# A change to a kernel

A Trainium2 kernel in Tile. Each change is traced through the code before it is run; then its result is given, and at the end why.

## The inputs

From the reference program:

~~~python
D_MODEL = 1024
BATCH = 1
SEQ = 1024
DEPTH = 1
HGRN_EXPAND = 128
HGRN_WIDTH = D_MODEL
HGRN_HEADS = HGRN_WIDTH // HGRN_EXPAND
HGRN_HEAD_V = HGRN_WIDTH // HGRN_HEADS
HGRN_CHUNK = 16
POOL_WINDOWS = (2, 4, 8, 16)
POOL_GROUPS = len(POOL_WINDOWS)
POOL_WIDTH = D_MODEL
POOL_GROUP_DIM = POOL_WIDTH // POOL_GROUPS
D_FF = 4 * D_MODEL
IN_COLS = 4 * HGRN_WIDTH + POOL_WIDTH + 2 * D_MODEL
DEEPNORM_ALPHA = (2.0 * DEPTH) ** 0.25
DEEPNORM_BETA = (8.0 * DEPTH) ** -0.25
LN_EPS = 1e-5
RMS_EPS = 1e-6
kernel_name = "hgrn2_multiscale_pool_gated_hybrid_deepnorm"
_drawn_inputs = setup_inputs
def setup_inputs(seed: int = 0) -> dict:
    key = jax.random.key(seed)
    ks = jax.random.split(key, 15)
    f32 = jnp.float32
    nrm = lambda k, s: jax.random.normal(k, s, f32)
    return {
        "x": nrm(ks[0], (BATCH, SEQ, D_MODEL)),
        "w_in": nrm(ks[1], (DEPTH, D_MODEL, IN_COLS)) * D_MODEL ** -0.5,
        "lb_logits": nrm(ks[2], (DEPTH + 1, HGRN_WIDTH)) * 0.5,
        "hgrn_norm_g": 1.0 + 0.05 * nrm(ks[3], (DEPTH, HGRN_WIDTH)),
        "w_a": nrm(ks[4], (DEPTH, HGRN_WIDTH, D_MODEL)) * HGRN_WIDTH ** -0.5,
        "w_pool": nrm(ks[5], (DEPTH, POOL_GROUPS, POOL_GROUP_DIM, POOL_GROUP_DIM)) * POOL_GROUP_DIM ** -0.5,
        "pool_scale": 1.0 + 0.05 * nrm(ks[6], (DEPTH, POOL_WIDTH)),
        "w_out": nrm(ks[7], (DEPTH, D_MODEL, D_MODEL)) * (D_MODEL ** -0.5) * DEEPNORM_BETA,
        "ln1_g": 1.0 + 0.05 * nrm(ks[8], (DEPTH, D_MODEL)),
        "ln1_b": 0.02 * nrm(ks[9], (DEPTH, D_MODEL)),
        "w_up": nrm(ks[10], (DEPTH, D_MODEL, D_FF)) * D_MODEL ** -0.5,
        "w_down": nrm(ks[11], (DEPTH, D_FF, D_MODEL)) * (D_FF ** -0.5) * DEEPNORM_BETA,
        "ln2_g": 1.0 + 0.05 * nrm(ks[12], (DEPTH, D_MODEL)),
        "ln2_b": 0.02 * nrm(ks[13], (DEPTH, D_MODEL)),
    }
def setup_inputs(seed=0):
    import zlib
    import numpy as np
    out = dict(_drawn_inputs(seed))
    spreads = {}
    factors = {'lb_logits': 6.24, 'hgrn_norm_g': 8.0, 'pool_scale': 4.593, 'ln1_b': 2.727, 'ln2_b': 2.755}
    for name, (base, spread) in spreads.items():
        noise = np.random.default_rng([zlib.crc32(name.encode()), seed]).standard_normal(out[name].shape)
        drawn = base * np.exp(spread * noise) if base else spread * noise
        out[name] = __import__('jax').numpy.asarray(drawn.astype(out[name].dtype))
    for name, factor in factors.items():
        out[name] = (out[name] * factor).astype(out[name].dtype)
    return out
~~~

## The kernel

This version passes the check below.

~~~python
import math
from contextlib import ExitStack
import concourse.bass as bass
import concourse.tile as tile
from concourse import mybir
from concourse.masks import make_identity
from concourse._compat import with_exitstack
F32 = mybir.dt.float32
F32R = mybir.dt.float32r
U32 = mybir.dt.uint32
AF = mybir.ActivationFunctionType
ALU = mybir.AluOpType
P = 128
S = 1024
D = 1024
FF = 4096
KT = D // P
HEADS = 8
HALF = 512
CH = HALF // P
SUB = 16
NB = HALF // SUB
HALO = 16
WINDOWS = (2, 4, 8, 16)
ALPHA = 2.0 ** 0.25
LN_EPS = 1e-5
RMS_EPS = 1e-6
QSCALE = float(P) ** -0.5
PSUM = bass.MemoryType.PSUM
@with_exitstack
def tile_hybrid_block(
    ctx: ExitStack,
    tc: tile.TileContext,
    x: bass.AP,
    w_in: bass.AP,
    lb_logits: bass.AP,
    hgrn_norm_g: bass.AP,
    w_a: bass.AP,
    w_pool: bass.AP,
    pool_scale: bass.AP,
    w_out: bass.AP,
    ln1_g: bass.AP,
    ln1_b: bass.AP,
    w_up: bass.AP,
    w_down: bass.AP,
    ln2_g: bass.AP,
    ln2_b: bass.AP,
    out: bass.AP,
):
    nc = tc.nc
    V, A, G, PE = nc.vector, nc.scalar, nc.gpsimd, nc.tensor
    x2, out2 = x[0], out[0]
    w_in, w_a, w_out, w_up, w_down, w_pool = (
        t[0] for t in (w_in, w_a, w_out, w_up, w_down, w_pool)
    )
    const = ctx.enter_context(tc.tile_pool(name="const", bufs=1))
    act = ctx.enter_context(tc.tile_pool(name="act", bufs=44))
    wp = ctx.enter_context(tc.tile_pool(name="wp", bufs=3))
    rows = ctx.enter_context(tc.tile_pool(name="rows", bufs=8))
    pp = ctx.enter_context(tc.tile_pool(name="pp", bufs=4, space=PSUM))
    seq = [0]
    def nm(s):
        seq[0] += 1
        return f"{s}_{seq[0]}"
    def act_tile():
        return act.tile([P, HALF], F32R, tag="act", name=nm("act"))
    def ps_tile(tag="pj", bufs=4):
        return pp.tile([P, HALF], F32, tag=tag, name=nm("ps_" + tag), bufs=bufs)
    def f(t):
        return t.bitcast(F32)
    def load_weight(src, shape, pool=None, tag="", bufs=3):
        n = shape[0] * shape[1]
        pool = pool or wp
        with tc.high_priority():
            raw = wp.tile([P, 1024], F32, tag="raw", name=nm("raw"), bufs=2)
            hi = pool.tile([P, 1024], F32R, tag=tag + "wh", name=nm("wh"), bufs=bufs)
            lo = pool.tile([P, 1024], F32R, tag=tag + "wl", name=nm("wl"), bufs=bufs)
            nc.sync.dma_start(out=raw[:, :n].rearrange("p (a b) -> p a b", b=shape[1]), in_=src)
            A.copy(hi[:, :n], raw[:, :n])
            V.tensor_sub(lo[:, :n], raw[:, :n], f(hi[:, :n]))
        return tuple(t[:, :n].rearrange("p (a b) -> p a b", b=shape[1]) for t in (hi, lo))
    def load_cols(src, c0, kt=KT, ncols=P):
        return load_weight(src[:, c0 : c0 + ncols].rearrange("(k p) c -> p k c", p=P), (kt, ncols))
    def load_rows(src, r0, **kw):
        return load_weight(src[r0 : r0 + P, :].rearrange("p (k c) -> p k c", c=HALF), (2, HALF), **kw)
    def mm3(ps, terms):
        n = len(terms)
        for i, (wh, wl, xh, xl) in enumerate(terms):
            PE.matmul(ps, wh, xh, start=i == 0, stop=False)
            PE.matmul(ps, wh, xl, start=False, stop=False)
            PE.matmul(ps, wl, xh, start=False, stop=i == n - 1)
    def split_act(src):
        hi, lo = act_tile(), act_tile()
        A.copy(hi, src)
        V.tensor_sub(lo, src, f(hi))
        return hi, lo
    ident = const.tile([P, P], F32, name="ident")
    make_identity(nc, ident)
    cmask = const.tile([P, P], F32, name="cmask")
    G.memset(cmask, 1.0)
    G.affine_select(
        out=cmask, in_=cmask, compare_op=ALU.is_ge, fill=0.0, base=0,
        pattern=[[1, P]], channel_multiplier=-1,
    )
    starts = const.tile([P, NB, SUB], F32, name="starts")
    G.memset(starts, 0.0)
    G.memset(starts[:, :, 0:1], 1.0)
    eps_rms = const.tile([P, 1], F32, name="eps_rms")
    G.memset(eps_rms, RMS_EPS)
    eps_ln = const.tile([P, 1], F32, name="eps_ln")
    G.memset(eps_ln, LN_EPS)
    inv_n = const.tile([P, HALO], F32, name="inv_n")
    for i in range(HALO):
        G.memset(inv_n[:, i : i + 1], 1.0 / (i + 1))
    att = [const.tile([P, CH, P], F32, name=f"att{i}") for i in range(2)]
    for t in att:
        G.memset(t, 0.0)
    xh = [[None] * KT for _ in range(2)]
    xl = [[None] * KT for _ in range(2)]
    def split_x(u, rt, th, tl):
        for k in range(KT):
            ps = ps_tile("tr", 2)
            for c in range(CH):
                PE.transpose(ps[:, c * P : (c + 1) * P], rt[c][:, k * P : (k + 1) * P], ident)
            th[u][k], tl[u][k] = split_act(ps)
    for u in range(2):
        rt = []
        for c in range(CH):
            xr = rows.tile([P, D], F32, tag="rows", name=nm("xr"))
            t = u * CH + c
            nc.sync.dma_start(out=xr, in_=x2[t * P : (t + 1) * P, :])
            rt.append(xr)
        split_x(u, rt, xh, xl)
    prm_r = const.tile([32, P], F32, name="prm_r")
    nc.sync.dma_start(out=prm_r[0:16, :], in_=lb_logits.rearrange("l (j p) -> (l j) p", p=P))
    nc.sync.dma_start(out=prm_r[16:24, :], in_=hgrn_norm_g[0].rearrange("(j p) -> j p", p=P))
    nc.sync.dma_start(out=prm_r[24:32, :], in_=pool_scale[0].rearrange("(j p) -> j p", p=P))
    prm = const.tile([P, 32], F32, name="prm")
    ps = ps_tile("tr", 2)
    PE.transpose(ps[:, 0:32], prm_r, ident[0:32, 0:32])
    V.tensor_copy(prm, ps[:, 0:32])
    g_col, pscale = prm[:, 16:24], prm[:, 24:32]
    lb = const.tile([P, 8], F32, name="lb")
    one_lb = const.tile([P, 8], F32, name="one_lb")
    e01 = const.tile([P, 16], F32, name="e01")
    V.tensor_max(lb, prm[:, 0:8], prm[:, 8:16])
    V.tensor_sub(e01[:, 0:8], prm[:, 0:8], lb)
    V.tensor_sub(e01[:, 8:16], prm[:, 8:16], lb)
    A.activation(e01, e01, AF.Exp)
    V.tensor_add(lb, e01[:, 0:8], e01[:, 8:16])
    V.reciprocal(lb, lb)
    V.tensor_mul(lb, lb, e01[:, 0:8])
    V.tensor_scalar(one_lb, lb, -1.0, 1.0, ALU.mult, ALU.add)
    with tc.tile_pool(name="tmp", bufs=1) as tmp:
        def tt(tag, bufs=1):
            return tmp.tile([P, HALF], F32, tag=tag, name=nm(tag), bufs=bufs)
        def tw(tag, bufs=1):
            return tmp.tile([P, HALO + HALF], F32, tag=tag, name=nm(tag), bufs=bufs)
        def small(tag, shape, bufs=2):
            return tmp.tile(shape, F32, tag=tag, name=nm(tag), bufs=bufs)
        def project(c0, evac):
            wh, wl = load_cols(w_in, c0)
            for u in range(2):
                ps = ps_tile()
                mm3(ps, [(wh[:, k], wl[:, k], xh[u][k], xl[u][k]) for k in range(KT)])
                with tc.high_priority():
                    evac(u, ps)
        def head_inputs(h):
            fs, qs, vs, og = [], [], [], []
            def ev_f(u, ps):
                t = tw("sig", 4)[:, :HALF]
                A.activation(t, ps, AF.Sigmoid)
                V.tensor_scalar(t, t, one_lb[:, h : h + 1], lb[:, h : h + 1], ALU.mult, ALU.add)
                fs.append(t)
            def ev_q(u, ps):
                t = tt("q", 3)
                A.activation(t, ps, AF.Sigmoid)
                V.scalar_tensor_tensor(t, ps, QSCALE, t, ALU.mult, ALU.mult)
                qs.append(t)
            def ev_v(u, ps):
                t = tt("tG")
                A.copy(t, ps)
                pt = ps_tile("tr", 2)
                for c in range(CH):
                    PE.transpose(pt[:, c * P : (c + 1) * P], t[:, c * P : (c + 1) * P], ident)
                t = tt("v", 3)
                A.copy(t, pt)
                vs.append(t)
            def ev_og(u, ps):
                t = tt("og", 3)
                A.activation(t, ps, AF.Sigmoid)
                og.append(t)
            project(1 * D + h * P, ev_f)
            project(0 * D + h * P, ev_q)
            project(2 * D + h * P, ev_v)
            project(3 * D + h * P, ev_og)
            return fs, qs, vs, og
        def blk(t):
            return t.rearrange("p (b s) -> p b s", s=SUB)
        def pair(t):
            return t.rearrange("p (b e s) -> p b e s", e=2, s=SUB)
        def half64(t, e):
            return t.rearrange("p (c e b s) -> p c e b s", e=2, b=2, s=2 * SUB)[:, :, e]
        def bc(a, shape):
            return a.unsqueeze(len(a.shape)).to_broadcast(shape)
        def hgrn(h, u, ft, q, v, og, state):
            fd = tt("tA")
            V.tensor_tensor_scan(fd, starts.rearrange("p b s -> p (b s)"), ft, 1.0, ALU.max, ALU.mult)
            V.tensor_scalar(ft, ft, -1.0, 1.0, ALU.mult, ALU.add)
            k = ft
            r = tt("tC")
            V.reciprocal(r, fd)
            T = small("T", [P, NB])
            G.tensor_copy(T, blk(fd)[:, :, SUB - 1])
            T2 = T.rearrange("p (b e) -> p b e", e=2)
            p32 = small("p32", [P, CH, 4])
            p32f = p32.rearrange("p c b -> p (c b)")
            G.tensor_mul(p32f, T2[:, :, 0], T2[:, :, 1])
            p64 = small("p64", [P, CH, 2])
            p32p = p32f.rearrange("p (b e) -> p b e", e=2)
            G.tensor_mul(p64.rearrange("p c e -> p (c e)"), p32p[:, :, 0], p32p[:, :, 1])
            dec = small("dec", [P, CH])
            G.tensor_mul(dec, p64[:, :, 0], p64[:, :, 1])
            eq = small("eq", [P, CH, 4])
            G.memset(eq[:, :, 0:1], 1.0)
            G.tensor_copy(eq[:, :, 1], p32[:, :, 0])
            G.tensor_copy(eq[:, :, 2], p64[:, :, 0])
            G.tensor_mul(eq[:, :, 3], p64[:, :, 0], p32[:, :, 2])
            ek = small("ek", [P, CH, 4])
            G.memset(ek[:, :, 3:4], 1.0)
            G.tensor_copy(ek[:, :, 2], p32[:, :, 3])
            G.tensor_copy(ek[:, :, 1], p64[:, :, 1])
            G.tensor_mul(ek[:, :, 0], p64[:, :, 1], p32[:, :, 1])
            V.tensor_mul(q, q, fd)
            kc = tt("tD")
            V.tensor_mul(kc, k, r)
            kr = tt("tE")
            V.tensor_mul(blk(kr), blk(kc), bc(T, [P, NB, SUB]))
            V.tensor_copy(pair(kc)[:, :, 0], pair(kr)[:, :, 0])
            qc = tt("tF")
            V.tensor_copy(pair(qc)[:, :, 1], pair(q)[:, :, 1])
            V.tensor_mul(
                pair(qc)[:, :, 0], pair(q)[:, :, 0],
                bc(pair(r)[:, :, 0, SUB - 1], [P, NB // 2, SUB]),
            )
            V.tensor_mul(pair(q)[:, :, 1], pair(q)[:, :, 1], bc(T2[:, :, 0], [P, NB // 2, SUB]))
            V.tensor_mul(pair(kr)[:, :, 0], pair(kr)[:, :, 0], bc(T2[:, :, 1], [P, NB // 2, SUB]))
            q64 = tmp.tile([P, CH, 2, 32], F32, tag="q64", name=nm("q64"))
            k64 = tmp.tile([P, CH, 2, 32], F32, tag="k64", name=nm("k64"))
            V.tensor_copy(q64[:, :, 0], half64(q, 1)[:, :, 0])
            V.tensor_mul(q64[:, :, 1], half64(q, 1)[:, :, 1], bc(p32[:, :, 2], [P, CH, 32]))
            V.tensor_copy(k64[:, :, 1], half64(kr, 0)[:, :, 1])
            V.tensor_mul(k64[:, :, 0], half64(kr, 0)[:, :, 0], bc(p32[:, :, 1], [P, CH, 32]))
            qi = tt("tA")
            b32 = lambda t: t.rearrange("p (b s) -> p b s", s=32)
            V.tensor_mul(b32(qi), b32(q), bc(eq.rearrange("p c b -> p (c b)"), [P, 16, 32]))
            ke = tt("tC")
            V.tensor_mul(b32(ke), b32(kr), bc(ek.rearrange("p c b -> p (c b)"), [P, 16, 32]))
            pt = ps_tile("tr", 2)
            for c in range(CH):
                PE.transpose(pt[:, c * P : (c + 1) * P], ke[:, c * P : (c + 1) * P], ident)
            ket = tt("tH")
            A.copy(ket, pt)
            ds = ps_tile("hg", 2)
            for c in range(CH):
                PE.matmul(ds[:, c * P : (c + 1) * P], ket[:, c * P : (c + 1) * P], v[:, c * P : (c + 1) * P], start=True, stop=True)
            st = tt("st", 2)
            for c in range(CH):
                o = st[:, c * P : (c + 1) * P]
                if state is None and c == 0:
                    V.tensor_copy(o, ds[:, 0:P])
                else:
                    prev = state[:, 3 * P :] if c == 0 else st[:, (c - 1) * P : c * P]
                    V.scalar_tensor_tensor(o, prev, dec[:, c : c + 1], ds[:, c * P : (c + 1) * P], ALU.mult, ALU.add)
            sc = ps_tile("hg", 2)
            for c in range(CH):
                w = slice(c * P, (c + 1) * P)
                PE.matmul(sc[:, w], kc[:, w], qc[:, w], start=True, stop=True)
            for c in range(CH):
                PE.matmul(
                    sc[0:64, c * P + 64 : (c + 1) * P],
                    k64[:, c].rearrange("p a b -> p (a b)"),
                    q64[:, c].rearrange("p a b -> p (a b)"),
                    start=True, stop=True,
                )
            for c in range(CH):
                for b in (0, 2):
                    lo = c * P + b * 32
                    PE.matmul(
                        sc[b * 32 : b * 32 + 32, lo + 32 : lo + 64],
                        kr[:, lo : lo + 32], q[:, lo + 32 : lo + 64], start=True, stop=True,
                    )
            at = att[(2 * h + u) % 2]
            V.copy_predicated(
                at, cmask.bitcast(U32).unsqueeze(1).to_broadcast([P, CH, P]),
                sc.rearrange("p (c t) -> p c t", t=P),
            )
            o = ps_tile("hg", 2)
            for c in range(CH):
                w = slice(c * P, (c + 1) * P)
                first = state is None and c == 0
                PE.matmul(o[:, w], at[:, c], v[:, w], start=True, stop=first)
                if not first:
                    prev = state[:, 3 * P :] if c == 0 else st[:, (c - 1) * P : c * P]
                    PE.matmul(o[:, w], qi[:, w], prev, start=False, stop=True)
            ss = small("ss", [P, CH])
            on = tt("tG")
            for c in range(CH):
                w = slice(c * P, (c + 1) * P)
                A.activation(on[:, w], o[:, w], AF.Square, accum_out=ss[:, c : c + 1])
            A.activation(ss, ss, AF.Sqrt, bias=eps_rms, scale=1.0 / P)
            V.reciprocal(ss, ss)
            for c in range(CH):
                w = slice(c * P, (c + 1) * P)
                A.activation(on[:, w], o[:, w], AF.Copy, scale=ss[:, c : c + 1])
            pt = ps_tile("tr", 2)
            for c in range(CH):
                PE.transpose(pt[:, c * P : (c + 1) * P], on[:, c * P : (c + 1) * P], ident)
            V.scalar_tensor_tensor(og, pt, g_col[:, h : h + 1], og, ALU.mult, ALU.mult)
            return st, split_act(og)
        m = [None] * 8
        def apply_w_a(hp, parts):
            ws = [load_rows(w_a, (hp + i) * P) for i in range(2)]
            for j in range(8):
                if m[j] is None:
                    m[j] = rows.tile([P, S], F32, tag="rows", name=nm("m"))
                for u in range(2):
                    ps = ps_tile()
                    mm3(ps, [
                        (*(w[:, j // CH, j % CH * P : (j % CH + 1) * P] for w in ws[i]), *parts[hp + i][u])
                        for i in range(2)
                    ])
                    mu = m[j][:, u * HALF : (u + 1) * HALF]
                    if hp == 0:
                        A.copy(mu, ps)
                    else:
                        V.tensor_add(mu, mu, ps)
        nxt = head_inputs(0)
        parts = {}
        for h in range(HEADS):
            fs, qs, vs, og = nxt
            state, parts[h] = None, []
            for u in range(2):
                state, hl = hgrn(h, u, fs[u], qs[u], vs[u], og[u], state)
                parts[h].append(hl)
            if h + 1 < HEADS:
                nxt = head_inputs(h + 1)
            if h >= 2 and h % 2 == 0:
                apply_w_a(h - 2, parts)
        def pool_inputs(g):
            pv = [[None, None], [None, None]]
            for i in range(2):
                def ev_pv(u, ps):
                    t = tw("sig", 4)
                    if u == 0:
                        G.memset(t[:, 0:HALO], 0.0)
                    else:
                        G.tensor_copy(t[:, 0:HALO], pv[i][0][:, HALF:])
                    A.copy(t[:, HALO:], ps)
                    pv[i][u] = t
                project(4 * D + (2 * g + i) * P, ev_pv)
            return pv
        pv = pool_inputs(0)
        apply_w_a(6, parts)
        merged = [[None] * KT for _ in range(2)]
        for g, win in enumerate(WINDOWS):
            if g:
                pv = pool_inputs(g)
            pl = [[None, None], [None, None]]
            for u in range(2):
                for i in range(2):
                    cur = pv[i][u]
                    for lev in range(g + 1):
                        s = 1 << lev
                        nx = tw("tA" if lev % 2 == 0 else "tC")
                        lo = 2 * s - 1
                        V.tensor_add(nx[:, lo:], cur[:, lo:], cur[:, lo - s : HALO + HALF - s])
                        cur = nx
                    pd = tt("tD")
                    V.scalar_tensor_tensor(pd, cur[:, HALO:], 1.0 / win, pv[i][u][:, HALO:], ALU.mult, ALU.subtract)
                    if u == 0:
                        V.tensor_mul(pd[:, : win - 1], cur[:, HALO : HALO + win - 1], inv_n[:, : win - 1])
                        V.tensor_sub(pd[:, : win - 1], pd[:, : win - 1], pv[i][u][:, HALO : HALO + win - 1])
                    hi = tmp.tile([P, HALF], F32R, tag="q", name=nm("plh"), bufs=3)
                    lo = tmp.tile([P, HALF], F32R, tag="v", name=nm("pll"), bufs=3)
                    A.copy(hi, pd)
                    V.tensor_sub(lo, pd, f(hi))
                    pl[u][i] = (hi, lo)
            wph, wpl = load_cols(w_pool[g], 0, kt=2, ncols=256)
            for i in range(2):
                j = 2 * g + i
                gb = [None, None]
                def ev_gb(u, ps):
                    gb[u] = tt("og", 3)
                    A.activation(gb[u], ps, AF.Sigmoid)
                def ev_ga(u, ps):
                    t = tt("tE")
                    A.activation(t, ps, AF.Sigmoid)
                    mu = m[j][:, u * HALF : (u + 1) * HALF]
                    V.tensor_mul(mu, mu, t)
                project(6 * D + j * P, ev_gb)
                project(5 * D + j * P, ev_ga)
                for u in range(2):
                    ps = ps_tile()
                    mm3(ps, [
                        (wph[:, c, i * P : (i + 1) * P], wpl[:, c, i * P : (i + 1) * P], *pl[u][c])
                        for c in range(2)
                    ])
                    V.scalar_tensor_tensor(gb[u], ps, pscale[:, j : j + 1], gb[u], ALU.mult, ALU.mult)
                    mu = m[j][:, u * HALF : (u + 1) * HALF]
                    V.tensor_add(mu, mu, gb[u])
                    merged[u][j] = split_act(mu)
    with tc.tile_pool(name="mlp", bufs=1) as mp:
        lng = {}
        for name, src in (("g1", ln1_g), ("b1", ln1_b), ("g2", ln2_g), ("b2", ln2_b)):
            lng[name] = mp.tile([P, D], F32, tag="ln_" + name[0], name="ln_" + name)
            nc.scalar.dma_start(out=lng[name], in_=src.to_broadcast([P, D]))
        def stats(t, cc, st):
            V.bn_stats(st[:, cc], t[:, cc * HALF : (cc + 1) * HALF])
        def layer_norm(t, st, gk, bk):
            mv = mp.tile([P, 4], F32, tag="lmv", name=nm("lmv"), bufs=4)
            V.bn_aggr(mv[:, 0:2], st)
            A.activation(mv[:, 2:3], mv[:, 1:2], AF.Sqrt, bias=eps_ln)
            V.reciprocal(mv[:, 2:3], mv[:, 2:3])
            V.tensor_scalar(mv[:, 3:4], mv[:, 0:1], mv[:, 2:3], -1.0, ALU.mult, ALU.mult)
            A.activation(t, t, AF.Identity, bias=mv[:, 3:4], scale=mv[:, 2:3])
            V.tensor_mul(t, t, lng[gk])
            G.tensor_add(t, t, lng[bk])
        def stat_tile():
            return mp.tile([P, 2, 6], F32, tag="lst", name=nm("lst"), bufs=8)
        moving = dict(pool=mp, tag="m", bufs=4)
        r = [None] * 8
        st1 = [None] * 8
        x1h = [[None] * KT for _ in range(2)]
        x1l = [[None] * KT for _ in range(2)]
        for cc in range(2):
            wo = []
            for k2 in range(0, KT, 2):
                hi, lo = load_weight(
                    w_out[k2 * P : (k2 + 2) * P, cc * HALF : (cc + 1) * HALF].rearrange("(k p) c -> p k c", p=P),
                    (2, HALF), **({} if cc == 0 and k2 < 6 else moving),
                )
                for k in range(2):
                    wo.append((hi[:, k], lo[:, k]))
            for t in range(8):
                u, c = divmod(t, CH)
                if cc == 0:
                    r[t] = rows.tile([P, D], F32, tag="rows", name=nm("r"))
                    st1[t] = stat_tile()
                    nc.sync.dma_start(out=r[t], in_=x2[t * P : (t + 1) * P, :])
                ps = ps_tile()
                w = slice(c * P, (c + 1) * P)
                mm3(ps, [(merged[u][k][0][:, w], merged[u][k][1][:, w], *wo[k]) for k in range(KT)])
                rc = r[t][:, cc * HALF : (cc + 1) * HALF]
                V.scalar_tensor_tensor(rc, rc, ALPHA, ps, ALU.mult, ALU.add)
                stats(r[t], cc, st1[t])
                if cc == 1:
                    layer_norm(r[t], st1[t], "g1", "b1")
                    if c == CH - 1:
                        split_x(u, r[u * CH : t + 1], x1h, x1l)
        def up(ws, u):
            hs = []
            for wh, wl in ws:
                ps = ps_tile()
                mm3(ps, [(wh[:, k], wl[:, k], x1h[u][k], x1l[u][k]) for k in range(KT)])
                with tc.high_priority():
                    rl = mp.tile([P, HALF], F32, tag="rl", name=nm("rl"), bufs=3)
                    A.activation(rl, ps, AF.Relu)
                    V.tensor_mul(rl, rl, rl)
                    hs.append(split_act(rl))
            return hs
        def down(hs, wd, u, first, last):
            for c in range(CH):
                t = u * CH + c
                w = slice(c * P, (c + 1) * P)
                st = stat_tile() if last else None
                for cc in range(2):
                    ps = ps_tile("hg" if cc else "pj", 2 if cc else 4)
                    mm3(ps, [
                        (hh[:, w], hl[:, w], wh[:, cc], wl[:, cc])
                        for (hh, hl), (wh, wl) in zip(hs, wd)
                    ])
                    y = r[t][:, cc * HALF : (cc + 1) * HALF]
                    if first:
                        V.scalar_tensor_tensor(y, y, ALPHA, ps, ALU.mult, ALU.add)
                    else:
                        V.tensor_add(y, y, ps)
                    if last:
                        stats(r[t], cc, st)
                if last:
                    layer_norm(r[t], st, "g2", "b2")
                    nc.sync.dma_start(out=out2[t * P : (t + 1) * P, :], in_=r[t])
        NF = 2
        blocks = [range(i, i + NF) for i in range(0, FF // P, NF)]
        for fb in blocks[:-2]:
            ws = [load_cols(w_up, i * P) for i in fb]
            hs = [up(ws, u) for u in range(2)]
            wd = [load_rows(w_down, i * P, **moving) for i in fb]
            for u in range(2):
                down(hs[u], wd, u, fb[0] == 0, False)
        ws = [load_cols(w_up, i * P) for i in blocks[-2]]
        hs = [up(ws, u) for u in range(2)]
        ws = [load_cols(w_up, i * P) for i in blocks[-1]]
        wd = [
            load_rows(w_down, i * P, **moving)
            for b in blocks[-2:] for i in b
        ]
        for u in range(2):
            hs[u] += up(ws, u)
            down(hs[u], wd, u, False, True)
_INS = [
    "x", "w_in", "lb_logits", "hgrn_norm_g", "w_a", "w_pool", "pool_scale", "w_out",
    "ln1_g", "ln1_b", "w_up", "w_down", "ln2_g", "ln2_b",
]
_OUTS = [((1, 1024, 1024), "float32")]
def kernel(**inputs):
    import numpy as _np
    import concourse.bacc as _bacc
    import concourse.tile as _tile
    from concourse import mybir as _mybir
    from concourse.bass_utils import run_bass_kernel_spmd as _run
    nc = _bacc.Bacc("TRN2", target_bir_lowering=False, num_devices=1)
    arrays, args = {}, []
    for name in _INS:
        a = _np.ascontiguousarray(inputs[name])
        arrays[f"in_{name}_dram"] = a
        args.append(nc.dram_tensor(f"in_{name}_dram", a.shape, _mybir.dt.from_np(a.dtype), kind="ExternalInput").ap())
    for i, (shape, dtype) in enumerate(_OUTS):
        dt = _mybir.dt.from_np(_np.dtype(dtype))
        args.append(nc.dram_tensor(f"out_{i}_dram", shape, dt, kind="ExternalOutput").ap())
    with _tile.TileContext(nc) as tc:
        tile_hybrid_block(tc, *args)
    r = _run(nc, [arrays], core_ids=[0])
    got = tuple(r.results[0][f"out_{i}_dram"] for i in range(len(_OUTS)))
    return got[0]
~~~

## The check

Each version is built for the chip and then run in the instruction-level simulator with its race detector on. The run must end, and the outputs must be finite and agree with the reference within bounds. A version can fail by a data race, a semaphore race, a deadlock, NaN or inf, wrong values, a read of memory that it has not written, or a refusal by the build. The simulator fills memory that was never written with NaN and refuses most reads of bytes that still belong to an earlier tile. Tile gives a tile its slot at its first write; tiles of one tag take their slots in the order in which the code first writes them, while other ready work may be reordered; a deadlock over slots is found when the kernel is built.

## Change 1, to the kernel above

~~~diff
--- before.py
+++ after.py
@@ -11,6 +11,7 @@
 AF = mybir.ActivationFunctionType
 ALU = mybir.AluOpType
 P = 128
+VB = 2
 S = 1024
 D = 1024
 FF = 4096
@@ -166,7 +167,7 @@
                 with tc.high_priority():
                     evac(u, ps)
         def head_inputs(h):
-            fs, qs, vs, og = [], [], [], []
+            fs, qs, og = [], [], []
             def ev_f(u, ps):
                 t = tw("sig", 4)[:, :HALF]
                 A.activation(t, ps, AF.Sigmoid)
@@ -177,24 +178,36 @@
                 A.activation(t, ps, AF.Sigmoid)
                 V.scalar_tensor_tensor(t, ps, QSCALE, t, ALU.mult, ALU.mult)
                 qs.append(t)
-            def ev_v(u, ps):
-                t = tt("tG")
-                A.copy(t, ps)
-                pt = ps_tile("tr", 2)
-                for c in range(CH):
-                    PE.transpose(pt[:, c * P : (c + 1) * P], t[:, c * P : (c + 1) * P], ident)
-                t = tt("v", 3)
-                A.copy(t, pt)
-                vs.append(t)
             def ev_og(u, ps):
                 t = tt("og", 3)
                 A.activation(t, ps, AF.Sigmoid)
                 og.append(t)
             project(1 * D + h * P, ev_f)
             project(0 * D + h * P, ev_q)
-            project(2 * D + h * P, ev_v)
             project(3 * D + h * P, ev_og)
-            return fs, qs, vs, og
+            return fs, qs, og
+        def pair_values(h):
+            ws = [
+                load_weight(
+                    w_in[k4 * P : (k4 + 4) * P, 2 * D + h * P : 2 * D + (h + 2) * P].rearrange("(k p) c -> p k c", p=P),
+                    (4, 2 * P),
+                )
+                for k4 in (0, 4)
+            ]
+            vs = []
+            for u in range(2):
+                v = tmp.tile([P, CH, 2, P], F32, tag="v", name=nm("v"), bufs=VB)
+                vs.append(v)
+                for c2 in range(0, CH, 2):
+                    ps = ps_tile()
+                    for c in range(2):
+                        w = slice((c2 + c) * P, (c2 + c + 1) * P)
+                        mm3(ps[:, c * 2 * P : (c + 1) * 2 * P], [
+                            (xh[u][k][:, w], xl[u][k][:, w], *(wt[:, k % 4] for wt in ws[k // 4])) for k in range(KT)
+                        ])
+                    with tc.high_priority():
+                        A.copy(v[:, c2 : c2 + 2].rearrange("p c h d -> p (c h d)"), ps)
+            return vs
         def blk(t):
             return t.rearrange("p (b s) -> p b s", s=SUB)
         def pair(t):
@@ -263,7 +276,7 @@
             A.copy(ket, pt)
             ds = ps_tile("hg", 2)
             for c in range(CH):
-                PE.matmul(ds[:, c * P : (c + 1) * P], ket[:, c * P : (c + 1) * P], v[:, c * P : (c + 1) * P], start=True, stop=True)
+                PE.matmul(ds[:, c * P : (c + 1) * P], ket[:, c * P : (c + 1) * P], v[:, c, h % 2], start=True, stop=True)
             st = tt("st", 2)
             for c in range(CH):
                 o = st[:, c * P : (c + 1) * P]
@@ -299,12 +312,12 @@
             for c in range(CH):
                 w = slice(c * P, (c + 1) * P)
                 first = state is None and c == 0
-                PE.matmul(o[:, w], at[:, c], v[:, w], start=True, stop=first)
+                PE.matmul(o[:, w], at[:, c], v[:, c, h % 2], start=True, stop=first)
                 if not first:
                     prev = state[:, 3 * P :] if c == 0 else st[:, (c - 1) * P : c * P]
                     PE.matmul(o[:, w], qi[:, w], prev, start=False, stop=True)
             ss = small("ss", [P, CH])
-            on = tt("tG")
+            on = tt("tH")
             for c in range(CH):
                 w = slice(c * P, (c + 1) * P)
                 A.activation(on[:, w], o[:, w], AF.Square, accum_out=ss[:, c : c + 1])
@@ -336,15 +349,20 @@
                     else:
                         V.tensor_add(mu, mu, ps)
         nxt = head_inputs(0)
+        vs_nxt = pair_values(0)
         parts = {}
         for h in range(HEADS):
-            fs, qs, vs, og = nxt
+            fs, qs, og = nxt
+            if h % 2 == 0:
+                vs = vs_nxt
             state, parts[h] = None, []
             for u in range(2):
                 state, hl = hgrn(h, u, fs[u], qs[u], vs[u], og[u], state)
                 parts[h].append(hl)
             if h + 1 < HEADS:
                 nxt = head_inputs(h + 1)
+                if h % 2:
+                    vs_nxt = pair_values(h + 1)
             if h >= 2 and h % 2 == 0:
                 apply_w_a(h - 2, parts)
         def pool_inputs(g):
@@ -381,8 +399,8 @@
                     if u == 0:
                         V.tensor_mul(pd[:, : win - 1], cur[:, HALO : HALO + win - 1], inv_n[:, : win - 1])
                         V.tensor_sub(pd[:, : win - 1], pd[:, : win - 1], pv[i][u][:, HALO : HALO + win - 1])
-                    hi = tmp.tile([P, HALF], F32R, tag="q", name=nm("plh"), bufs=3)
-                    lo = tmp.tile([P, HALF], F32R, tag="v", name=nm("pll"), bufs=3)
+                    hl = tmp.tile([P, 2, HALF], F32R, tag="v", name=nm("pl"), bufs=VB)
+                    hi, lo = hl[:, 0], hl[:, 1]
                     A.copy(hi, pd)
                     V.tensor_sub(lo, pd, f(hi))
                     pl[u][i] = (hi, lo)
~~~

### Trace

1. The diff, hunk by hunk.
 - `VB = 2`: a new constant, the depth of tag "v".
 - `head_inputs` loses `ev_v` and the projection at `2 * D`, and returns three lists. Its "tG", "tr" and "v" tiles go.
 - `pair_values(h)`: two weights (4, 256), four `ps_tile()` banks of tag "pj", and two tiles `[P, CH, 2, P]` of tag "v".
 - `ds` and `o` read `v[:, c, h % 2]` in place of `v[:, w]`.
 - `on` moves from "tG" to "tH".
 - The head loop reads `vs_nxt` on even h and refills it after odd h.
 - In the pool loop, `hi` (tag "q", 3) and `lo` (tag "v", 3) become halves of one tile `[P, 2, HALF]` of tag "v", depth `VB`.

2. Space per partition. Before: tG 2048 plus v 3 x 2048 = 8192. After: v holds max(4 x 2 x 128 x 4, 2 x 512 x 4) = 4096 bytes, times 2 = 8192. Tag "q" stays at three slots because of `ev_q`. The totals match.

3. Values computed by `pair_values`. Is the layout the right way round? The stationary operand is `xh[u][k][:, w]`, [128 channels, 128 tokens]. The moving one is `wt[:, k % 4]`, [128 channels, 256 columns]. The Trainium skill's TensorE page gives a matmul as `lhsT.T @ rhs`, so the output is [tokens, 256]: columns 0–127 are head h and 128–255 head h+1. The old path produced [value, token] and transposed it, giving the same orientation. The weight source covers rows `k4*P .. (k4+4)*P`, and `ws[k // 4]` with `k % 4` picks row block k. For k = 0, 3 and 7 that is ws[0] slice 0, ws[0] slice 3 and ws[1] slice 3. The three products are hi·hi, hi·lo and lo·hi, as before. Closed.

4. PSUM in `pair_values`. Two groups of 256 columns share one 2 KiB bank, and each begins with `start=True`. Does the second start spoil the first? `mm3` for c=0 issues all 24 matmuls, stop included, before c=1 begins. The PSUM page says such a flag clears bits over the bank, not data, so a finished group keeps its sums. The evacuation `A.copy(v[:, c2 : c2 + 2]..., ps)` moves 512 columns ordered (c, h, d), which matches `ps` at `c * 2 * P`. Closed.

5. Consumers. `v[:, c, h % 2]` is [128, 128] with unit step, F32 like `ket` and `at`. Head 0 reads half 0 and head 1 half 1. `vs` stays bound on odd h. At h=1, `vs_nxt = pair_values(2)` follows `head_inputs(2)`, and at h=7 the guard `h + 1 < HEADS` stops it. All operands are written under those names before being read.

6. Slots of "v" in the head loop. `pair_values(0)` takes both slots. `pair_values(2)` needs them back after the last reads in `hgrn(1, 0)` and `hgrn(1, 1)`, both written earlier. Does `hgrn` need any tile that queues behind `pair_values(2)`? It takes PSUM tags "tr" and "hg", never "pj", so the wait resolves. The last pair, heads 6 and 7, is released by `hgrn(7, 1)` before the pool loop.

7. `on` on "tH", depth 1. `ket` is last read by the `ds` matmuls, which do not depend on `on`. `on` is last read by its transposes, and the next `ket` comes after them. No cycle.

8. Slots of "v" in the pool loop. For g=0 the nest `for u` / `for i` writes pl[0][0], pl[0][1], pl[1][0], pl[1][1], four tiles of tag "v", before any matmul that reads them. With depth 2, pl[0][0] and pl[0][1] take both slots. Who frees one?

9. Readers of pl[0][*]: `mm3(ps, [(wph..., *pl[u][c]) for c in range(2)])`, for i in 0..1 and u in 0..1. Their order is (i=0,u=0), (i=0,u=1), (i=1,u=0), (i=1,u=1). Both pl[0][0] and pl[0][1] are read at (i=0,u=0) and again at (i=1,u=0). Neither slot is freed before the (i=1,u=0) matmuls run.

10. Could (i=1,u=0) run early? Its `ps = ps_tile()` is of tag "pj", and tiles of one tag are first written in code order. Ahead of it in "pj" is the bank of (i=0,u=1). That bank's first write is the c=0 matmul with `xh` = pl[1][0]'s `hi`. pl[1][0] cannot take a slot until pl[0][0] or pl[0][1] is released. The chain is:
 - pl[1][0] waits for the release of a pl[0] tile;
 - that waits for (i=1,u=0);
 - its bank waits for the first write of (i=0,u=1)'s bank;
 - that waits for pl[1][0].
 This is a closed cycle.

11. The passing code also wrote four tiles into fewer slots, three each in "q" and "v", so why was there no cycle? There pl[1][0] had the third slot. The first matmul of (i=0,u=1) could therefore write its bank, and only its c=1 terms waited on pl[1][1]. The banks behind it could then be taken: the four projections of i=1 rotate through the other three, and (i=1,u=0) frees pl[0][0]. On "og" the old arrangement held one gate from i=0 and two from i=1, exactly three. Depth 3 was the minimum, and depth 2 falls below it. Reordering cannot help, since every link is a data read, a slot release or the first-write order within one tag.

12. Remaining places. `hl[:, 0]` and `hl[:, 1]` are distinct 512-element halves, and `f(hi)` bitcasts a slice as `load_weight` already does. Two weights of `pair_values` fit three "wh"/"wl" slots. Nothing else found.

13. Forecast: the head loop's new value path looks sound in layout, accumulation and space. The pool loop needs four live "v" tiles with two slots, and the third cannot be placed before a matmul whose PSUM bank queues behind that tile's own consumer. The cycle holds on every schedule from g=0 and is met while slots are assigned, at build time, before any value is computed. A deadlock is the expected failure.

Verdict before the run: it deadlocks (chance of passing: 3 in 100).

### Result

The version deadlocked.

~~~text
DeadlockException: Deadlock detected!
Tile r_1098_6852 (needed by I-6854, InstDMACopy from kernel.py::468) is waiting for a slot of tag 'rows' of pool 'rows' (bufs=8); all of that tag's slots are held by m_328_2121, m_331_2138, m_334_2155, m_337_2172, m_340_2189, m_343_2206, m_346_2223, m_349_2240.
Tile pl_808_5082 (needed by I-5083, InstTensorCopy from kernel.py::404) is waiting for a slot of tag 'v' of pool 'tmp' (bufs=2); all of that tag's slots are held by pl_802_5066, pl_805_5075.
Tile tD_810_5087 (needed by I-5088, InstTensorScalarPtr from kernel.py::398) is waiting for a slot of tag 'tD' of pool 'tmp' (bufs=1); all of that tag's slots are held by tD_807_5080.
Tile wh_856_5395 (needed by I-5398, InstTensorCopy from kernel.py::80) is waiting for a slot of tag 'wh' of pool 'wp' (bufs=3); all of that tag's slots are held by wh_813_5093, wh_836_5247, wh_843_5307.
Tile raw_885_5558 (needed by I-5561, InstDMACopy from kernel.py::79) is waiting for a slot of tag 'raw' of pool 'wp' (bufs=2); all of that tag's slots are held by raw_855_5394, raw_862_5456.
If the tiles on a line above must be live at the same time, raise bufs= for their tag or give some of them another tag.
  line 549, in kernel: with _tile.TileContext(nc) as tc:
~~~

## Trying a fix

Step 10 of the trace found this cycle. In the message, pl_808_5082 is g=0's pl[1][0], and the holders pl_802_5066 and pl_805_5075 are pl[0][0] and pl[0][1]. A third home is given to hi and to lo; the free slots of "q" and "st" supply it.

~~~diff
--- before.py
+++ after.py
@@ -400,6 +400,6 @@
                         V.tensor_mul(pd[:, : win - 1], cur[:, HALO : HALO + win - 1], inv_n[:, : win - 1])
                         V.tensor_sub(pd[:, : win - 1], pd[:, : win - 1], pv[i][u][:, HALO : HALO + win - 1])
-                    hl = tmp.tile([P, 2, HALF], F32R, tag="v", name=nm("pl"), bufs=VB)
-                    hi, lo = hl[:, 0], hl[:, 1]
+                    hi = tmp.tile([P, HALF], F32R, tag="q", name=nm("plh"), bufs=3)
+                    lo = tmp.tile([P, HALF], F32R, tag="st" if u else "v", name=nm("pll"), bufs=VB)
                     A.copy(hi, pd)
                     V.tensor_sub(lo, pd, f(hi))
~~~

The third hi has the third slot of "q". All four lo tiles fit: two in "v" for u=0, two in "st" for u=1, whose states die with the head loop. So pl[1][0] waits on no gate projection's bank behind it. No tag grows, and the space total stays as before, where VB = 3 would add 4096 bytes. The remaining risk is a fault in the new value path that the deadlock hid, such as group order within a shared PSUM bank. Chance of passing: 90 in 100.

The patched version passed the check.

The pass confirms that the patch cures the deadlock, and that `pair_values` gives values within the bounds in the simulator; the patched version was not run on a chip. It gives up the merged `pl` tile of the pool loop and keeps the new value path and its "v" depth of 2. Raising `VB` to 3 would break the cycle too, but by the printed tile shapes it does not fit. The pools "const", "act", "wp", "rows" and "tmp" already take about 212,000 bytes per partition. Another 4096 would pass the roughly 208 KiB (212,992 bytes) that the Trainium skill's SBUF page gives as usable.

## Why change 1 failed

The rule that decides the case is the stated one on tiles: tiles of one tag are first written in the order in which the code writes them. It makes every later "pj" bank wait behind the first matmul that reads the waiting tile. The message names the slots; the "pj" link comes from the code and that rule. The original kernel was protected by depth 3 on "q".

On a chip. The build stops while the instructions are being ordered, so no program exists and nothing reaches a chip.

The trace in hindsight. The forecast was right, and by the real cause. Steps 8 to 10 decided it, and they hold.

Step 13 is false in "needs four live "v" tiles with two slots". Three slots suffice, as step 11 itself counts ("Depth 3 was the minimum"). The patched version shows it for `hi`, which has three slots of "q" for four tiles: the `hi` of pl[1][1] can wait for a u = 0 tile to be released.

The deadlock message agrees with step 6: the "v" waiter and both holders are `pl` tiles, so the `pair_values` tiles had already got and given up their slots. The patched version keeps the layout and the half-bank groups of steps 3 to 5, and its pass speaks for them in the simulator.

To carry over. When a change leaves a tag fewer slots or gives it more tiles, count the tiles written before the first release. Then check whether the reader that would release one needs a slot, in SBUF or PSUM, whose tag queues behind a consumer of the tile still waiting.
